# A change to a kernel

A Trainium2 kernel in raw Bass. Each change is traced through the code before it is run; then its result is given, and at the end why.

## The inputs

From the reference program:

~~~python
D_MODEL = 1024
BATCH = 1
SEQ = 512
DEPTH = 1
MEM_LEN = 256
D_MIX = D_MODEL
SSD_DIM = D_MIX // 2
SSD_HEAD_DIM = 64
SSD_HEADS = SSD_DIM // SSD_HEAD_DIM
SSD_GROUPS = 2
SSD_STATE = 64
CONV_K = 4
CHUNK = 128
SB_DIM = D_MIX - SSD_DIM
SB_HEAD_DIM = 64
SB_HEADS = SB_DIM // SB_HEAD_DIM
Q_BLOCK = 128
XA_HEADS = 4
XA_HEAD_DIM = 128
XA_DIM = XA_HEADS * XA_HEAD_DIM
D_FF = 4 * D_MODEL
EPS = 1e-5
GN = SSD_GROUPS * SSD_STATE
CONV_DIM = SSD_DIM + 2 * GN
IN_DIM = SSD_DIM + CONV_DIM + SSD_HEADS + 3 * SB_DIM
DEPTH_2 = 2
CHUNK_2 = 64
N_META = 16
N_MIXERS = 2
EPS_2 = 1e-6
GLA_HEADS = 4
GLA_KEY = D_MODEL // 2
GLA_DK = GLA_KEY // GLA_HEADS
GLA_DV = D_MODEL // GLA_HEADS
GLA_GATE_RANK = 16
GLA_TAU = 16.0
GLA_IN = 2 * GLA_KEY + 2 * D_MODEL
ATT_HEADS = 8
ATT_HEAD_DIM = D_MODEL // ATT_HEADS
KV_LATENT = 256
IDX_HEADS = 8
IDX_DIM = 64
TOPK_MAX = 256
DSA_IN = ATT_HEADS * ATT_HEAD_DIM + KV_LATENT + IDX_HEADS * IDX_DIM + IDX_DIM + IDX_HEADS
REL_BUCKETS = 32
def setup_inputs(seed=0):
    out = dict(first_inputs(seed))
    for name, value in second_inputs(seed + 1).items():
        if name != "x":
            out[name + "_2"] = value
    return out
def setup_inputs(seed=0):
    import zlib
    import numpy as np
    out = dict(_drawn_inputs(seed))
    spreads = {}
    factors = {'norm_xa_g': 8.0, 'norm_mem_g': 6.289, 'dsa_g_kv_2': 4.302}
    for name, (base, spread) in spreads.items():
        noise = np.random.default_rng([zlib.crc32(name.encode()), seed]).standard_normal(out[name].shape)
        drawn = base * np.exp(spread * noise) if base else spread * noise
        out[name] = __import__('jax').numpy.asarray(drawn.astype(out[name].dtype))
    for name, factor in factors.items():
        out[name] = (out[name] * factor).astype(out[name].dtype)
    return out
~~~

## The kernel

This version passes the check below. Parts that the changes do not touch are left out, as marked.

~~~python
from contextlib import ExitStack
import numpy as np
import concourse.bass as bass
from concourse import mybir
F32 = mybir.dt.float32
F32R = mybir.dt.float32r
ALU = mybir.AluOpType
ACT = mybir.ActivationFunctionType
AX = mybir.AxisListType
P = 128
D = 1024
KD = D // P
S1 = 512
META = 16
# ... lines 15 to 25 left out
UNIT = 2048
# ... lines 27 to 57 left out
        self.unit0, self.tile0 = unit0, tile0
# ... lines 59 to 62 left out
    def tile(self, j, m, i):
        n = self.tile0 + j * self.tpu + m
        return n % 2, n // 2 + i * self.tpu, n + 2 * i * self.tpu
# ... lines 66 to 93 left out
def build(nc, weights, x_t, mem_t, meta_t, cols, consts, w_a2b, rel_t, rel_dram, w_sums, out):
# ... lines 95 to 97 left out
    with ctx:
# ... lines 99 to 103 left out
        def sem(name):
            if name not in sems:
                sems[name] = ctx.enter_context(nc.semaphore(name))
            return sems[name]
        h = sb("h", [P, KD, T2])
        w_raw = sb("w_raw", [P, 2, UNIT])
        w_hi = sb("w_hi", [P, 2, UNIT], F32R)
        w_lo = sb("w_lo", [P, 2, UNIT], F32R)
# ... lines 112 to 116 left out
        tmp = sb("tmp", [P, 4, T2])
        squares = sb("squares", [P, 2, T2])
        scale_d = sb("scale_d", [P, T2])
# ... lines 120 to 143 left out
        lins = pb("lin", [P, 4, 512])
        lin = [lins[:, 0:2, :], lins[:, 2:4, :]]
# ... lines 146 to 195 left out
        v_hi = sb("v_hi", [P, KD, T2], F32R, scope=v_scope)
        v_lo = sb("v_lo", [P, KD, T2], F32R, scope=v_scope)
# ... lines 198 to 249 left out
        def link(eng, ins):
            name = f"{eng.engine.name}_chain"
            chains[name] = chains.get(name, 0) + 1
            ins.then_inc(sem(name), 1)
            eng.wait_ge(sem(name), chains[name])
# ... lines 255 to 266 left out
        def h_tile(k, n):
            return wide(h, k, n) if n == T2 else one(h, k, META, T2)
# ... lines 269 to 313 left out
        def sp_unit(sp, unit):
            s, q = unit % 2, quad_seq.get(unit)
            if unit > 1:
                sp.wait_ge(sem("w_lo_ready"), unit - 1)
# ... lines 318 to 324 left out
            if q:
                sp.wait_ge(sem("w_lo_ready"), quad_units[q - 1] + 1)
            sp.wait_ge(sem("sum_s4"), made)
            sp.dma_start(w_sum[:, :], w_sums[q][:, 0:3 * BLOCK_W]).then_inc(sem("quad_sums"), 16)
        def quad_hi(act, unit, part, tiles_before):
            q = quad_seq[unit]
            if part == 0:
                act.wait_ge(sem("lin_done"), tiles_before)
# ... lines 333 to 344 left out
                nc.scalar.activation(ws_hi[:, q % 2, :], w_sum[:, :], ACT.Copy).then_inc(sem("w_hi_ready"), 1)
        def quad_lo(dve, unit, part):
            q = quad_seq[unit]
            if part == 3:
                dve.wait_ge(sem("w_hi_ready"), unit + 1)
                nc.vector.tensor_tensor(ws_lo[:, q % 2, :], w_sum[:, :], ws_hi[:, q % 2, :].bitcast(F32), ALU.subtract)\
                    .then_inc(sem("w_lo_ready"), 1)
# ... lines 352 to 374 left out
        def split_hi(act, unit, i, tiles_before):
            s = unit % 2
            if not isinstance(tiles_before, int) or tiles_before:
                act.wait_ge(sem("lin_done"), tiles_before)
            act.wait_ge(sem(f"w_loaded{s}"), 16 * (unit // 2 + 1) + 16 * i)
            n = split_width(unit, i)
            nc.scalar.activation(w_hi[:, s, 0:n], w_raw[:, s, 0:n], ACT.Copy).then_inc(sem("w_hi_ready"), 1)
        def split_lo(dve, unit, i, does):
            s = unit % 2
            dve.wait_ge(sem("w_hi_ready"), unit + 1 + 2 * i)
            n = split_width(unit, i)
            does.tensor_tensor(w_lo[:, s, 0:n], w_raw[:, s, 0:n], w_hi[:, s, 0:n].bitcast(F32),
                               ALU.subtract).then_inc(sem("w_lo_ready"), 1)
        def next_hi(act, L, j, i):
            if L.last and 2 * i + j == L.units - 1:
                return
            split_hi(act, L.unit0 + j + 1, i, L.tile(j, 0, i)[2])
        def next_lo(dve, L, j, i, does=nc.vector):
            if L.last and 2 * i + j == L.units - 1:
                return
            split_lo(dve, L.unit0 + j + 1, i, does)
# ... lines 396 to 400 left out
        def pe_first_unit(pe, L, hi, lo, N):
            w = [t[:, 0, :].rearrange("p (k n) -> p k n", k=L.kc) for t in (w_hi, w_lo)]
            pe.wait_ge(sem("w_hi_ready"), 1)
            for p, (wp, xp_) in enumerate(((w[0], hi), (w[1], hi), (w[0], lo))):
                if p == 1:
                    pe.wait_ge(sem("w_lo_ready"), 1)
                for m in range(L.tpu):
                    for k in range(L.kc):
# ... lines 409 to 412 left out
                        last = nc.tensor.matmul(lin[m][:, 0, 0:L.n], wp[:, k, m * P:(m + 1) * P],
                                                xp_[:, k, 0:L.n], start=(k == 0 and p == 0),
                                                stop=(k == L.kc - 1 and p == 2))
                    if p == 2:
                        last.then_inc(sem("lin_done"), 1)
        def pe_linear(pe, L, hi, lo, first=0, ready=None, after=None, k_banks=1, between=None, first_unit=0,
                      deep=False):
            def unit(j, i):
# ... lines 421 to 423 left out
                s = (L.unit0 + j) % 2
                pe.wait_ge(sem("w_lo_ready"), L.unit0 + j + 1 + 2 * i)
# ... lines 426 to 431 left out
                w = [t[:, s, :].rearrange("p (k n) -> p k n", k=L.kc) if L.kc != 6 else
                     t[:, s, 0:6 * 256].rearrange("p (k n) -> p k n", k=6) for t in (w_hi, w_lo)]
                for m in range(L.tpu):
                    slot, before, _ = L.tile(j, m, i)
# ... lines 436 to 442 left out
                    for half_n, k in order:
                        if waits and half_n == 0:
                            ready(k)
                        for p, (wp, xp_) in enumerate(((w[0], hi), (w[0], lo), (w[1], hi))):
                            if L.token_major:
                                a = xp_[:, k, starts[m]:starts[m] + P]
                                if width > 512:
                                    nc.tensor.matmul(lin[slot][:, 1, :], a, wp[:, k, 512:width],
                                                     start=(k == 0 and p == 0), stop=(k == L.kc - 1 and p == 2))
                                o, b = lin[slot][:, 0, 0:min(width, 512)], wp[:, k, 0:min(width, 512)]
                            else:
                                n = HALF if L.n == T2 else L.n
                                group = L.kc // k_banks
                                o = lin[slot][:, half_n + k // group + spare % 2, 0:n]
                                a = wp[:, k, m * P:(m + 1) * P]
                                b = xp_[:, k, first + half_n * n:first + half_n * n + n]
# ... lines 459 to 464 left out
                    last.then_inc(sem("lin_done"), 1)
# ... lines 466 to 471 left out
        def pe_first_pair(pe, L, hi, lo, ready):
            pe.wait_ge(sem("w_lo_ready"), L.unit0 + 1)
            w = [t[:, L.unit0 % 2, :].rearrange("p (k n) -> p k n", k=L.kc) for t in (w_hi, w_lo)]
            def step(m, k):
                slot = L.tile(0, m, 0)[0]
                for x in range(2):
                    for p, (wp, xp_) in enumerate(((w[0], hi), (w[0], lo), (w[1], hi))):
                        mm = nc.tensor.matmul(lin[slot][:, x, 0:HALF], wp[:, k, m * P:m * P + P],
                                              xp_[:, k, x * HALF:x * HALF + HALF],
                                              start=(k == 0 and p == 0), stop=(k == L.kc - 1 and p == 2))
                return mm
            for m in range(2):
                slot, taken, _ = L.tile(0, m, 0)
                pe.wait_ge(sem(f"lin_taken{slot}"), taken)
                for k in range(L.kc - 1):
                    if m == 0:
                        ready(k)
                    step(m, k)
            ready(L.kc - 1)
            for m in range(2):
                step(m, L.kc - 1).then_inc(sem("lin_done"), 1)
        def act_evacuate(act, L, tile, after=None):
            def unit(j, i):
                next_hi(act, L, j, i)
                for m in range(L.tpu):
                    do_at(after, 2 * i + j, m)
                    slot, _, n = L.tile(j, m, i)
                    act.wait_ge(sem("lin_done"), n + 1)
                    tile(j, i, m, slot).then_inc(sem(f"lin_taken{slot}"), 1)
            for_units(act, L, unit, after is not None)
        def act_splits(act, L, after=None):
# ... lines 503 to 507 left out
        def dve_splits(dve, L, does=nc.vector, after=None):
            def unit(j, i):
                next_lo(dve, L, j, i, does)
# ... lines 511 to 513 left out
        def next_splits_after(eng, L):
            u = L.unit0 + 2
            eng.wait_ge(sem(f"w_loaded{u % 2}"), 16 * (u // 2 + 1))
        def dve_evacuate(dve, L, tile, after=None):
            def unit(j, i):
                next_lo(dve, L, j, i)
                if after is not None and is_first(j, i):
                    after()
                for m in range(L.tpu):
                    slot, _, n = L.tile(j, m, i)
                    dve.wait_ge(sem("lin_done"), n + 1)
# ... lines 525 to 528 left out
        def dve_residual(dve, L, scale=None, N=None, after=None, scale2=None, after_first=None, splits_from=0):
            base = KD * residual_layers.index(L.name)
            def unit(j, i):
                if not (is_first(j, i) and splits_from):
                    next_lo(dve, L, j, i)
                if after is not None and is_first(j, i):
                    after()
                for m in range(L.tpu):
                    slot, before, n = L.tile(j, m, i)
                    t, par = (2 * i + j) * L.tpu + m, (j * L.tpu + m) % 2
                    ht = h_tile(t, L.n)
                    dve.wait_ge(sem("lin_done"), n + 1)
                    if scale is None:
                        nc.vector.tensor_tensor(ht, ht, psum_tile(slot, L.n), ALU.add)\
                            .then_inc(sem(f"lin_taken{slot}"), 1)
                        dve.wait_ge(sem(f"lin_taken{slot}"), before + 1)
                        nc.vector.engine_nop().then_inc(sem("h_added"), 1)
                    elif scale2 is not None:
                        halves = tmp[:, 2, 0:L.n], tmp[:, 3, 0:L.n]
                        nc.vector.tensor_tensor(halves[0], lin[slot][:, 0, 0:L.n], scale, ALU.mult)
                        nc.vector.tensor_tensor(halves[1], lin[slot][:, 1, 0:L.n], scale2, ALU.mult)\
                            .then_inc(sem(f"lin_taken{slot}"), 1)
                        dve.wait_ge(sem(f"lin_taken{slot}"), before + 1)
                        link(dve, nc.vector.tensor_tensor(halves[0], halves[0], halves[1], ALU.add))
                        nc.vector.tensor_tensor(ht, ht, halves[0], ALU.add).then_inc(sem("h_added"), 1)
                        dve.wait_ge(sem("h_added"), base + t + 1)
                    else:
                        out_t = like_psum(tmp[:, 2 + par, 0:L.n], L.n)
                        nc.vector.tensor_tensor(out_t, psum_tile(slot, L.n), like_psum(scale, L.n), ALU.mult)\
                            .then_inc(sem(f"lin_taken{slot}"), 1)
                        dve.wait_ge(sem(f"lin_taken{slot}"), before + 1)
                        nc.vector.tensor_tensor(ht, ht, out_t, ALU.add).then_inc(sem("h_added"), 1)
                        dve.wait_ge(sem("h_added"), base + t + 1)
                    if N is not None and N.hi is not None:
                        dve_operand(dve, N, t)
                if after_first is not None and is_first(j, i):
                    after_first()
            for_units(dve, L, unit, N is not None)
        def act_mix_output(act):
            base = KD * residual_layers.index(WB.name)
            nc.scalar.preload_act_table(ACT.Sqrt)
            next_hi(act, WB, 0, 0)
            act_root(act, l_sb)
# ... lines 572 to 578 stand in the diff
            next_lo(dve, WB, 0, 0)
# ... lines 580 to 595 stand in the diff
            base = KD * residual_layers.index(L.name)
            def unit(j, i):
                if not (is_first(j, i) and splits_from):
                    next_hi(act, L, j, i)
                if after is not None and is_first(j, i):
                    after()
                for m in range(L.tpu):
                    t, par = (2 * i + j) * L.tpu + m, (j * L.tpu + m) % 2
                    act.wait_ge(sem("h_added"), base + t + 1)
# ... lines 605 to 607 left out
        class LaterNorm:
            def __init__(self, n, eps, first, tile, gain, hi, lo, slots=(0,), square_scale=None, tokens=(),
                         k=KD, to=None, bank=0, roots=None, quad=False):
                self.k, self.to = k, scale_d if to is None else to
# ... lines 612 to 621 left out
            def wait_operand(self, eng, k):
                eng.wait_ge(sem("operand_lo"), self.tiles0 + k + 1)
# ... lines 624 to 637 left out
        def dve_quad_sums(dve, N, j):
# ... lines 639 to 643 left out
            nc.vector.tensor_tensor(t4, t4, t2, ALU.add).then_inc(sem("quad_raw"), 1)
# ... lines 645 to 661 left out
        def pool_final(pool):
# ... lines 663 to 665 left out
            for t in range(KD - 1):
# ... lines 667 to 669 left out
                nc.gpsimd.tensor_tensor(acc, acc, tmp[:, t % 2, 0:S1], ALU.add).then_inc(sem("square_added"), 1)
            pool.wait_ge(sem("square_root"), l_fin.roots0 + 2)
            pool.wait_ge(sem("out_gained"), KD)
            for t in (KD - 2, KD - 1):
                nc.gpsimd.tensor_tensor(h[:, t, META:T2], h[:, t, META:T2], scale_d[:, 0:S1], ALU.mult)\
                    .then_inc(sem("out_pool"), 1)
        def pe_final(pe):
            last = (KD - 1) % 2
            def keep_clock(times):
                for _ in range(times):
                    nc.tensor.matmul(lins[:, 1, 0:S1], w_hi[:, 0, 0:P], x_hi[:, 0, 0:S1], start=True, stop=True)
# ... lines 681 to 692 left out
            for bank in (0, 1):
                nc.tensor.matmul(lins[:, bank, 0:S1], const("ones"), tmp[:, 2, 0:S1], start=True, stop=True)\
                    .then_inc(sem("square_sums"), 1)
        def act_final(act):
# ... lines 697 to 701 left out
            nc.scalar.activation(scale_d[:, 0:S1], lins[:, 1, 0:S1], ACT.Copy).then_inc(sem("square_root"), 1)
        def dve_final(dve):
# ... lines 704 to 710 left out
            for t in range(0, KD - 2, 2):
                dve.wait_ge(sem("out_gained"), t + 2)
                nc.vector.tensor_tensor(h[:, t:t + 2, META:T2], h[:, t:t + 2, META:T2],
                                        lins[:, 0:1, 0:S1].broadcast_to([P, 2, S1]), ALU.mult)\
# ... lines 715 to 726 left out
        def pool_squares(pool, N, sums_before):
# ... lines 728 to 731 left out
            with pool.Fori(0, N.k * len(N.slots) // 2) as i:
                for s in range(2):
# ... lines 734 to 737 left out
                    nc.gpsimd.tensor_tensor(acc, acc, tmp[:, s, 0:N.n], ALU.add).then_inc(sem("square_added"), 1)
        def dve_squares(dve, N):
            for t in range(N.k):
# ... lines 741 to 743 left out
                nc.vector.tensor_tensor(acc, acc, tmp[:, t % 2, 0:N.n], ALU.add).then_inc(sem("square_added"), 1)
        TOKEN_SUMS = 300
        def pe_squares(pe, N):
            pe.wait_ge(sem("square_added"), N.added0 + N.k * len(N.slots))
            for q, slot in enumerate(reversed(N.slots)):
# ... lines 749 to 756 left out
                for x, (t0, _) in enumerate(N.tokens):
# ... lines 758 to 766 left out
        def act_root(act, N):
# ... lines 768 to 770 left out
            if len(N.slots) == 2:
                whole, tok = sums_of(N, 1)
                nc.scalar.activation(half(scale_d[:, :]), whole, ACT.Copy, scale=EPS2)
# ... lines 774 to 809 left out
        class Norm:
# ... lines 811 to 819 left out
            def sem(self, what):
                return sem(f"norm_{what}")
            def wait(self, eng, what, n):
                eng.wait_ge(self.sem(what), self.base[what] + n)
# ... lines 824 to 909 left out
        l_xa = LaterNorm(S1, EPS1, 0, tile_of(h, S1, META), gain_of("g_xa"), *v_parts(S1))
# ... lines 911 to 919 left out
        Z, XBC, DT, Q, K, V = (layer[n] for n in ("z", "xbc", "dt", "q", "k", "v"))
        XK, XV, WA, WB, XQ, XO = (layer[n] for n in ("xk", "xv", "w_out_a", "w_out_b", "xq", "xo"))
        def act_projections(act):
# ... lines 923 to 929 left out
            def softplus():
                slot, before, _ = DT.tile(0, 0, 0)
# ... lines 932 to 964 left out
        def dve_projections(dve):
            def scaled(t):
                return nc.vector.tensor_tensor(t, t, scale_d[:, 0:S1], ALU.mult)
            def conv(t):
                slot, before, _ = XBC.tile(t // 2 % 2, t % 2, t // 4)
# ... lines 970 to 990 left out
            slot, _, n = DT.tile(0, 0, 0)
            dve.wait_ge(sem("lin_done"), n + 1)
# ... lines 993 to 1155 left out
        def dve_ssd_out(dve, c):
# ... lines 1157 to 1173 left out
            nc.vector.engine_nop().then_inc(sem("ssd_state"), 1)
# ... lines 1175 to 1214 left out
        def pool_stick_zeros(pool):
            pool.wait_ge(sem("dt_tok_ready"), 1)
            for hd in range(2):
                _, other, s = sb_halves(hd)
# ... lines 1219 to 1222 left out
        def sb_logits(pe, hd):
# ... lines 1224 to 1227 left out
            _, _, s = sb_halves(hd)
# ... lines 1229 to 1241 left out
        def pe_stick(pe):
# ... lines 1243 to 1261 left out
            def weights_of(unit, kc):
                pe.wait_ge(sem("w_lo_ready"), unit + 1)
# ... lines 1264 to 1278 left out
            def memory_values(u, m):
                w, o = weights_of(XV.unit0 + u, 8), bank(XV_FILL[u])[:, m * 256:m * 256 + 256]
                for k in range(KD):
                    for q, (wp, xp_) in enumerate(((w[0], x_hi), (w[0], x_lo), (w[1], x_hi))):
                        mm = nc.tensor.matmul(o, memory_part(xp_, k)[:, m * P:m * P + P], wp[:, k, :],
# ... lines 1284 to 1290 left out
            def mixed(t):
                w, o = weights_of(WA.unit0 + t // 4, 4), bank(WA_FILL + t)
                for k in range(4):
                    if t == 0:
                        l_ssd.wait_operand(pe, k)
                    for r, (wp, xp_) in enumerate(((w[0], x_hi), (w[0], x_lo), (w[1], x_hi))):
                        mm = nc.tensor.matmul(o, wp[:, k, t % 4 * P:t % 4 * P + P], xp_[:, k, 0:S1],
# ... lines 1298 to 1324 left out
        def act_stick(act):
# ... lines 1326 to 1330 left out
            def next_unit(hd):
                if hd == 0:
                    split_hi(act, XK.unit0 + 1, 0, V.tiles_end)
                elif hd < 5 or hd == 6:
                    unit, done = {1: (XV.unit0, 1), 2: (XV.unit0 + 1, 2), 3: (WA.unit0, 3), 4: (WA.unit0 + 1, 5),
                                  6: (WB.unit0, 9)}[hd]
# ... lines 1337 to 1353 left out
            def ssd_root():
                act.wait_ge(sem("fill_done"), SUM_FILL + 1)
                for x, done in enumerate(("square_sums", "fill_taken")):
# ... lines 1357 to 1389 left out
        def dve_stick(dve):
            def stays(hd):
# ... lines 1392 to 1394 left out
                nc.vector.scalar_tensor_tensor(stay[:, :], sb_whole(hd), 0.0, stay_e[:, :], ALU.max, ALU.add)\
# ... lines 1396 to 1400 left out
            def output(t):
                dve.wait_ge(sem("sb_pv"), 2 * t + 2)
                nc.vector.tensor_copy(o_t[:, t, :], lin[1][:, 1, :]).then_inc(sem("sb_out"), 1)
                dve.wait_ge(sem("sb_out"), t + 1)
            def memory_keys(u):
# ... lines 1406 to 1408 left out
                nc.vector.tensor_tensor(xk_t[:, 2 * u:2 * u + 2, :], fill_bank.rearrange("p (a n) -> p a n", a=2),
                                        scale_d[:, 0:MEM].unsqueeze(1).broadcast_to([P, 2, MEM]), ALU.mult)\
# ... lines 1411 to 1428 left out
            for hd in range(8):
# ... lines 1430 to 1437 left out
                if hd in (0, 1, 2, 3, 4, 6):
                    split_lo(dve, XK.unit0 + (hd if hd < 5 else 5) + 1, 0, nc.vector)
# ... lines 1440 to 1451 left out
                        dve_operand(dve, l_ssd, t)
            output(3)
            dve_operand(dve, l_sb, 3)
            dve.wait_ge(sem("mixed_added"), KD)
        def cross_logits(hd, t, n=1):
            if hd % 2 == 0:
                return aux[:, t // 2, t % 2 * MEM:(t % 2 + n) * MEM]
            return lins[:, 1 + t // 2 * 2, t % 2 * MEM:(t % 2 + n) * MEM]
        def cross_out(hd):
# ... lines 1461 to 1466 stand in the diff
                slot, before, _ = XQ.tile(t // 2, m, 0)
# ... lines 1468 to 1475 stand in the diff
                mm.then_inc(sem("lin_done"), 1)
            def logits(hd):
                slot, before, _ = XQ.tile(hd // 2, hd % 2, 0)
                pe.wait_ge(sem(f"lin_taken{slot}"), before + 1)
                if hd >= 2:
                    pe.wait_ge(sem("xa_exp"), hd - 1)
                for t in range(4):
                    mm = nc.tensor.matmul(cross_logits(hd, t), xq_t[:, hd, t * P:t * P + P], xk_t[:, hd, :],
# ... lines 1484 to 1502 left out
            def output(t, heads):
                unit, m = XO.unit0 + t // 4, t % 4
                w = [x[:, unit % 2, :].rearrange("p (k n) -> p k n", k=4) for x in (w_hi, w_lo)]
                slot, before, _ = XO.tile(t // 4, m, 0)
                pe.wait_ge(sem("w_lo_ready"), unit + 1)
                pe.wait_ge(sem(f"lin_taken{slot}"), before)
                for k in heads:
                    pe.wait_ge(sem("xa_lo"), max(k + 1, 2))
                    for p, (wp, xp_) in enumerate(((w[0], x_hi), (w[0], x_lo), (w[1], x_hi))):
                        mm = nc.tensor.matmul(lin[slot][:, 0, :], wp[:, k, m * P:m * P + P], xp_[:, k, 0:S1],
# ... lines 1513 to 1521 stand in the diff
            turn(0)
            logits(2)
            query(3)
            turn(1)
            logits(3)
            mix(0)
            mix(1)
            turn(2)
# ... lines 1530 to 1541 left out
        def act_cross(act):
# ... lines 1543 to 1559 left out
            next_hi(act, XQ, 0, 0)
            act_root(act, l_xa)
            nc.scalar.preload_act_table(ACT.Exp)
            next_hi(act, XQ, 1, 0)
# ... lines 1564 to 1572 left out
            split_hi(act, XO.unit0 + 1, 0, XQ.tiles_end)
# ... lines 1574 to 1576 left out
        def dve_cross(dve):
            def taken(t):
                slot, _, n = XQ.tile(t // 2, t % 2, 0)
                dve.wait_ge(sem("lin_done"), n + 1)
                nc.vector.tensor_tensor(xq_t[:, t, :], lin[slot][:, 0, :], scale_d[:, 0:S1], ALU.mult)\
# ... lines 1582 to 1587 left out
                link(dve, ins)
                nc.vector.tensor_scalar(x_stat[:, hd, 1, :], x_stat[:, hd, 0, :], -XA_SCALE, None, ALU.mult)\
                    .then_inc(sem("xa_max"), 1)
            def normalized(hd):
                dve.wait_ge(sem("xa_exp"), hd + 1)
                link(dve, nc.vector.reciprocal(x_stat[:, hd, 0, :], x_stat[:, hd, 2, :]))
                nc.vector.tensor_tensor(xp[:, hd % 2, :, :], xp[:, hd % 2, :, :],
                                        spread(x_stat[:, hd, 0, :], [P, 4, MEM]), ALU.mult).then_inc(sem("xa_p"), 1)
            def output_lo(hd):
# ... lines 1597 to 1607 stand in the diff
            maxima(1)
            maxima(2)
            normalized(1)
            taken(3)
            normalized(2)
            maxima(3)
            output_lo(0)
            output_lo(1)
            normalized(3)
            split_lo(dve, XO.unit0 + 1, 0, nc.vector)
# ... lines 1618 to 1626 left out
        QUAD_BANK = {"p1": (aux, 0), "p6": (aux, 1), "p2": (aux, 2), "p4": (lins, 0), "p5": (lins, 1), "p7": (lins, 2),
                     "p3": (lins, 3)}
        def quad_order(L):
            return ("p1", "p2", "p6", "p7", "p5") + (("p4", "p3") if L.tile0 % 2 == 0 else ("p3", "p4"))
        def quad_done(L, t, product):
            return 6 * quad_seq[L.unit0 + t] + quad_order(L).index(product) + 1
        def pe_quad_unit(pe, L, t):
            n, hf, unit = L.n, L.n // 2, L.unit0 + t
# ... lines 1635 to 1637 left out
            for name in quad_order(L):
# ... lines 1639 to 1641 left out
                elif name == "p6":
                    pe.wait_ge(sem("quad_lo"), N.quads0 + 4)
                    pe.wait_ge(sem("w_lo_ready"), unit + 1)
                if bank is lins:
# ... lines 1646 to 1648 left out
                for k in range(4):
# ... lines 1650 to 1652 left out
                    else:
                        w = [x[:, s, c0:c0 + P] for x in (w_hi, w_lo)]
                    if name in ("p1", "p2", "p3"):
                        kk, x0 = {"p1": (k, 0), "p2": (4 + k, 0), "p3": (4 + k, hf)}[name]
                        x = [v[:, kk, x0:x0 + hf] for v in (v_hi, v_lo)]
                    else:
                        x = [v[:, ("p5", "p4", "p6", "p7").index(name), k, 0:hf] for v in (vt_hi, vt_lo)]
                    for p, (wp, xp_) in enumerate(((w[0], x[0]), (w[0], x[1]), (w[1], x[0]))):
                        mm = nc.tensor.matmul(bank[:, b, 0:hf], wp, xp_, start=(k == 0 and p == 0),
                                              stop=(k == 3 and p == 2))
                if name == quad_order(L)[-1]:
                    mm.then_inc(sem("lin_done"), 2)
# ... lines 1665 to 1668 left out
        def wait_product(eng, L, t, product):
            if product == quad_order(L)[-1]:
                eng.wait_ge(sem("lin_done"), L.tile(t % 2, 0, t // 2)[2] + 2)
# ... lines 1672 to 1677 left out
        def dve_quad_top(dve, L, t):
            hf = L.n // 2
            wait_product(dve, L, t, "p6")
            dve.wait_ge(sem("quad_copy"), quad_seq[L.unit0 + t] + 1)
            nc.vector.tensor_tensor(tmp[:, 0:2, 0:hf], spread_row(tmp[:, 0, hf:2 * hf]), aux[:, 1:3, 0:hf], ALU.add)\
                .then_inc(sem("quad_top"), 1)
        def dve_quad_mid(dve, L, t):
            unit, hf, n = L.unit0 + t, L.n // 2, L.n
            wait_product(dve, L, t, "p5")
            dve.wait_ge(sem("quad_top"), quad_seq[unit] + 1)
            nc.vector.tensor_tensor(tmp[:, 0:2, hf:n], spread_row(tmp[:, 0, 0:hf]), lins[:, 1:3, 0:hf], ALU.subtract)\
                .then_inc(sem("quad_mid"), 1)
        def dve_quad_second_row(dve, L, t):
            unit, hf, n = L.unit0 + t, L.n // 2, L.n
            wait_product(dve, L, t, "p4")
            dve.wait_ge(sem("quad_mid"), quad_seq[unit] + 1)
            return nc.vector.tensor_tensor(tmp[:, 2, 0:n].rearrange("p (x n) -> p x n", x=2),
                                           lins[:, 0:2, 0:hf], spread_row(tmp[:, 1, hf:n]), ALU.subtract)
        def dve_quad_first_row(dve, L, t):
            hf, n = L.n // 2, L.n
            wait_product(dve, L, t, "p3")
            dve.wait_ge(sem("quad_mid"), quad_seq[L.unit0 + t] + 1)
            return nc.vector.tensor_tensor(tmp[:, 3, hf:n], tmp[:, 0, hf:n], lins[:, 3, 0:hf], ALU.add)
        def next_quad_hi(act, L, t, *parts):
            for part in parts:
                if t + 1 in L.quads:
                    quad_hi(act, L.unit0 + t + 1, part, L.tile(t % 2, 0, t // 2)[2])
                elif part == 1:
                    next_hi(act, L, t % 2, t // 2)
        def next_quad_lo(dve, L, t, *parts):
            for part in parts:
                if t + 1 in L.quads:
                    quad_lo(dve, L.unit0 + t + 1, part)
                elif part == 1:
                    next_lo(dve, L, t % 2, t // 2)
        UP_SUMS = {0: (0,), 1: (1, 2), 2: (3,)}
        UP_PARTS = {1: (0,), 2: (1, 2)}
        def act_relu2(act, L, after=None):
            base = hidden0[L.name]
            def relu(t, m):
                slot, _, n = L.tile(t % 2, m, t // 2)
                act.wait_ge(sem("lin_done"), n + 1)
                nc.scalar.activation(tmp[:, m, 0:S1], psum_tile(slot, S1), ACT.Relu).then_inc(sem(f"lin_taken{slot}"), 1)
            def high(t, m):
                k = 2 * t + m
                act.wait_ge(sem("u_made"), base + k + 1)
# ... lines 1724 to 1760 left out
        def dve_relu2(dve, L, after=None):
            base = hidden0[L.name]
            def squared(t, m):
                slot, before, _ = L.tile(t % 2, m, t // 2)
# ... lines 1765 to 1767 left out
            def low(t, m):
                k = 2 * t + m
                dve.wait_ge(sem("u_hi"), base + k + 1)
                nc.vector.tensor_tensor(one(u_lo, k, 0, S1), tmp[:, 3 - m if t in L.quads else 2 + m, 0:S1],
                                        one(u_hi, k, 0, S1).bitcast(F32), ALU.subtract).then_inc(sem("u_lo"), 1)
            def quad_squared(t):
                slot, before, _ = L.tile(t % 2, 0, t // 2)
                other, other_before, _ = L.tile(t % 2, 1, t // 2)
# ... lines 1776 to 1783 left out
            def quad_low(t):
                for m in range(2):
                    low(t, m)
                dve.wait_ge(sem("u_lo"), base + 2 * t + 2)
                if t + 1 not in L.quads:
                    nc.vector.engine_nop().then_inc(sem(f"lin_taken{L.tile(t % 2, 1, t // 2)[0]}"), 1)
            for t in range(L.units):
# ... lines 1791 to 1800 left out
                if t in L.quads:
                    dve_quad_top(dve, L, t)
                    next_quad_lo(dve, L, t, 3)
                    slot, before, _ = L.tile(t % 2, 0, t // 2)
# ... lines 1805 to 1892 left out
        def pe_gla_projections(pe):
            pe_linear(pe, GQ, v_hi, v_lo, ready=lambda k: l_mix0.wait_operand(pe, k),
# ... lines 1895 to 1923 left out
        def pe_gates(pe):
# ... lines 1925 to 1936 left out
            def step(c):
                n, r0, rows = GCHUNK[c]
                t0 = TOK[n][0] + r0
                if c + 1 < len(GCHUNK):
                    new(c + 1)
                else:
                    pe.wait_ge(sem("gla_state"), 4 * c + 4)
                if c >= 2:
                    pe.wait_ge(sem("gla_out"), c - 1)
                for f in range(8):
                    mm = nc.tensor.matmul(aux[:, 2 + c % 2, f * 64:f * 64 + rows],
                                          gla_s[:, c % 2, f // 2, (f % 2) * P:(f % 2) * P + P],
                                          gq_t[:, f // 2, t0:t0 + rows], start=True, stop=True)
                mm.then_inc(sem("gla_read"), 1)
# ... lines 1951 to 1977 left out
        def act_gates(act):
# ... lines 1979 to 1985 left out
            def silu(t):
                slot, before, _ = GR.tile(t // 2 % 2, t % 2, t // 4)
# ... lines 1988 to 2031 left out
        def dve_gates(dve):
# ... lines 2033 to 2058 left out
            for t in range(KD):
# ... lines 2060 to 2067 left out
                slot, _, n = GR.tile(t // 2 % 2, t % 2, t // 4)
                dve.wait_ge(sem("lin_done"), n + 1)
# ... lines 2070 to 2077 left out
        def act_swiglu(act, L, after=None):
            base, silu0 = hidden0[L.name], hidden0[L.name] - hidden0["up0a"]
# ... lines 2080 to 2084 left out
            def high(t):
                act.wait_ge(sem("u_made"), base + t + 1)
# ... lines 2087 to 2114 left out
        def dve_swiglu(dve, L, after=None):
            base, silu0, hf = hidden0[L.name], hidden0[L.name] - hidden0["up0a"], L.n // 2
            u = tmp[:, 2, 0:L.n]
            N, part_a = NORM_OF[L.name[0:3]], L.name[3] == "a"
            def gate(t):
                slot, _, n = L.tile(t % 2, 0, t // 2)
                dve.wait_ge(sem("lin_done"), n + 1)
# ... lines 2122 to 2125 left out
                nc.vector.engine_nop().then_inc(sem("gate_made"), 1)
            def quad_gate(t):
                slot, before, _ = L.tile(t % 2, 1, t // 2)
# ... lines 2129 to 2135 left out
            def made(t):
                slot, _, n = L.tile(t % 2, 1, t // 2)
# ... lines 2138 to 2141 left out
                dve.wait_ge(sem("lin_done"), n + 1)
                nc.vector.tensor_tensor(like_psum(u, L.n), like_psum(tmp[:, 0, 0:L.n], L.n), psum_tile(slot, L.n),
                                        ALU.mult).then_inc(sem("u_made"), 1)
            def low(t):
                slot, before, _ = L.tile(t % 2, 1, t // 2)
                dve.wait_ge(sem("u_hi"), base + t + 1)
# ... lines 2148 to 2154 left out
            for t in range(L.units):
# ... lines 2156 to 2172 left out
                if t in L.quads:
                    slot, before, _ = L.tile(t % 2, 0, t // 2)
# ... lines 2175 to 2194 left out
        def pe_swiglu(pe, n, N):
            for part in "abc":
                up = layer[f"up{n}{part}"]
                def u_ready(k, up=up):
                    k = k + 1 if k in up.quads and k + 1 in up.quads else k
                    slot, before, _ = up.tile(k % 2, 1, k // 2)
                    pe.wait_ge(sem(f"lin_taken{slot}"), before + 1)
                first = part == "a"
                pe_linear(pe, up, v_hi, v_lo, ready=(lambda k: N.wait_operand(pe, k)) if first else None,
# ... lines 2204 to 2220 left out
        KW, QI, C_, AQ, DK, DV, AOUT = (layer[n] for n in ("kw", "qi", "c", "aq", "dk", "dv", "a_out"))
# ... lines 2222 to 2232 left out
        STEPS = [(n, hd) for n in TILES for hd in range(8)]
# ... lines 2234 to 2243 left out
        def pe_index(pe):
            def between(m, half_n, k):
                step = (2 * m + half_n) * KD + k
# ... lines 2247 to 2252 left out
                if step >= 2:
                    pe.wait_ge(sem("index_relu"), step - 1)
# ... lines 2255 to 2260 left out
        def act_index(act):
            for step, (n, hd) in enumerate(STEPS):
                act.wait_ge(sem("index_dot"), step + 1)
                if step >= 4:
                    act.wait_ge(sem("index_added"), step - 3)
                nc.scalar.activation(as_bank(tmp[:, step % 4, 0:KEYS[n]], n), index_banks(step), ACT.Relu,
                                     scale=IDX_SCALE).then_inc(sem("index_relu"), 1)
        def dve_index(dve):
# ... lines 2269 to 2274 left out
            for step, (n, hd) in enumerate(STEPS):
                s, r, w = scores_of(n), tmp[:, step % 4, 0:KEYS[n]], wi_tok[:, n - 1, hd:hd + 1]
                dve.wait_ge(sem("index_relu"), step + 1)
                if hd == 0:
                    ins = nc.vector.tensor_scalar(s, r, w, None, ALU.mult)
                else:
                    dve.wait_ge(sem("index_added"), step)
# ... lines 2282 to 2285 left out
            step = len(STEPS)
            dve.wait_ge(sem("index_added"), step)
# ... lines 2288 to 2359 left out
        def pe_first_logits(pe):
            slot, before, _ = AQ.tile(0, 0, 0)
            pe.wait_ge(sem(f"lin_taken{slot}"), before + 1)
            slot, before, _ = DK.tile(0, 0, 0)
# ... lines 2364 to 2520 left out
        def act_dsa_projections(act):
# ... lines 2522 to 2524 left out
            act.wait_ge(sem("lin_done"), n + 1)
            nc.scalar.activation(half(wi_row[:, :]), lin[slot][64:72, :, 0:HALF], ACT.Copy, scale=W_IDX_SCALE)\
# ... lines 2527 to 2529 left out
            for u in range(2):
                next_hi(act, QI, u, 0)
                for m in range(2):
                    t = 2 * u + m
                    slot, _, n = QI.tile(u, m, 0)
                    act.wait_ge(sem("lin_done"), n + 1)
                    nc.scalar.activation(qi_parts[0:64, 2 * t, :], lin[slot][0:64, 0, :], ACT.Copy)
                    nc.scalar.activation(qi_parts[64:128, 2 * t + 1, :], lin[slot][64:128, 0, :], ACT.Copy)\
                        .then_inc(sem("qi_hi"), 1)
        def dve_dsa_projections(dve):
            next_lo(dve, KW, 0, 0)
            dve_root(dve, l_mix1)
            slot, _, n = KW.tile(0, 0, 0)
            dve.wait_ge(sem("lin_done"), n + 1)
            dve.wait_ge(sem("wi_row"), 1)
            for r in (0, 64):
                ins = nc.vector.tensor_tensor(half(ki_t[r:r + 64, :]), lin[slot][0:64, :, 0:HALF],
                                              half(scale_d[0:64, :]), ALU.mult)
# ... lines 2548 to 2551 left out
            def qi_lo(j, i, m, slot):
                t = 2 * (2 * i + j) + m
                dve.wait_ge(sem("qi_hi"), t + 1)
                nc.vector.tensor_tensor(qi_parts[64:128, 2 * t, :], lin[slot][0:64, 0, :],
                                        qi_parts[0:64, 2 * t, :].bitcast(F32), ALU.subtract)
                return nc.vector.tensor_tensor(qi_parts[0:64, 2 * t + 1, :], lin[slot][64:128, 0, :],
                                               qi_parts[64:128, 2 * t + 1, :].bitcast(F32), ALU.subtract)
            dve_evacuate(dve, QI, qi_lo)
        def dve_latent(dve, m):
            slot, _, n = C_.tile(0, m, 0)
            dve.wait_ge(sem("lin_done"), n + 1)
            nc.vector.tensor_tensor(half(c_t[:, m, :]), psum_tile(slot, T2), half(scale_d[:, :]), ALU.mult)\
                .then_inc(sem(f"lin_taken{slot}"), 1)
        def pool_stick(pool):
# ... lines 2566 to 2568 left out
            def add_square(N, t):
# ... lines 2570 to 2572 left out
                nc.gpsimd.tensor_tensor(acc, acc, tmp[:, t % 2, 0:N.n], ALU.add).then_inc(sem("square_added"), 1)
# ... lines 2574 to 2619 left out
        def _(sp):
            sp.dma_start(w_raw[:, 0, :], weights[0]).then_inc(sem("w_loaded0"), 16)
# ... lines 2622 to 2636 left out
        def _(act):
# ... lines 2638 to 2656 left out
            nc.scalar.activation(v_hi[:, :, 0:META], meta_tile(2), ACT.Copy).then_inc(sem("meta_hi"), 1)
# ... lines 2658 to 2679 left out
        def _(pool):
            pool.dma_start(rel_row[:, :], rel_t).then_inc(sem("rel_loaded"), 16)
            pool_distance_bias(pool)
            pool_quad_base(pool, "ff1", *"abcd")
            pool.wait_ge(sem("conv_sum"), 6)
            pool.dma_start(mem_in[:, :, :], mem_t).then_inc(sem("mem_loaded"), 16)
            pool_quad_pairs(pool, "ff1")
            pool_stick_zeros(pool)
            pool_squares(pool, l_mem, 0)
            pool_quad_triples(pool, "ff1")
# ... lines 2690 to 2695 stand in the diff
            pool_quad_triples(pool, "up0")
            pool_quad_fours(pool, "up0")
            pool_quad_base(pool, "up1", *"abc")
            pool_squares(pool, l_mix0, l_mix0.idx)
            pool_quad_pairs(pool, "up1")
            pool_quad_triples(pool, "up1")
            next_splits_after(pool, GR)
            dve_splits(pool, GR, nc.gpsimd)
            pool_gates(pool)
# ... lines 2705 to 2718 left out
        def _(dve):
# ... lines 2720 to 2750 left out
            nc.vector.tensor_reduce(squares[:, 1, 0:META], meta_tile(3).rearrange("p k t -> p t k"), AX.X, ALU.add)
            dve.wait_ge(sem("meta_hi"), 1)
            link(dve, nc.vector.tensor_tensor(v_lo[:, :, 0:META], meta_tile(2), v_hi[:, :, 0:META].bitcast(F32),
# ... lines 2754 to 2772 left out
        def _(pe):
# ... lines 2774 to 2787 left out
            pe_linear(pe, KW, v_hi, v_lo, ready=lambda k: l_mix1.wait_operand(pe, k),
                      after={(0, 0): lambda: pe_squares(pe, l_mix1)})
            pe_linear(pe, QI, v_hi, v_lo, first=META)
            pe_index_weights(pe)
            pe_linear(pe, C_, v_hi, v_lo, between=pe_index(pe))
            pe_linear(pe, AQ, v_hi, v_lo, first=META,
# ... lines 2794 to 2898 left out
    out = nc.dram_tensor("out_t", (P, KD, S1), F32, kind="ExternalOutput").ap()
# ... lines 2900 to 2904 left out
~~~

## The check

Each version is built for the chip and then run in the instruction-level simulator with its race detector on. The run must end, and the outputs must be finite and agree with the reference within bounds. A version can fail by a data race, a semaphore race, a deadlock, NaN or inf, wrong values, a read of memory that it has not written, or a refusal by the build. The simulator fills memory that was never written with NaN and refuses most reads of bytes that still belong to an earlier tile.

## Change 1, to the kernel above

~~~diff
--- before.py
+++ after.py
@@ -572,7 +572,7 @@
             for t in range(KD):
                 act.wait_ge(sem("h_added"), base + t + 1)
                 act_operand(act, l_xa, t, t % 2)
-                if t == 4:
+                if t == 2:
                     next_hi(act, WB, 1, 0)
         def dve_mix_output(dve):
             base = KD * residual_layers.index(WB.name)
@@ -580,16 +580,15 @@
             dve_root(dve, l_sb)
             for t in range(KD):
                 slot, before, n = WB.tile(t // 4, t % 4, 0)
-                ht, out_t = h_tile(t, S1), tmp[:, 2 + t % 2, 0:S1]
+                ht, out_t = h_tile(t, S1), lin[slot][:, t // 2 % 2, 0:S1]
                 dve.wait_ge(sem("lin_done"), n + 1)
-                nc.vector.tensor_tensor(out_t, lin[slot][:, t // 2 % 2, 0:S1], scale_d[:, 0:S1], ALU.mult)\
-                    .then_inc(sem(f"lin_taken{slot}"), 1)
+                link(dve, nc.vector.tensor_tensor(out_t, out_t, scale_d[:, 0:S1], ALU.mult))
+                nc.vector.tensor_tensor(ht, ht, out_t, ALU.add).then_inc(sem(f"lin_taken{slot}"), 1)
                 dve.wait_ge(sem(f"lin_taken{slot}"), before + 1)
-                nc.vector.tensor_tensor(ht, ht, out_t, ALU.add).then_inc(sem("h_added"), 1)
-                dve.wait_ge(sem("h_added"), base + t + 1)
+                nc.vector.engine_nop().then_inc(sem("h_added"), 1)
                 if t:
                     dve_operand(dve, l_xa, t - 1)
-                if t == 5:
+                if t == 3:
                     next_lo(dve, WB, 1, 0)
             dve_operand(dve, l_xa, KD - 1)
         def act_residual(act, L, N, after=None, splits_from=0):
@@ -1461,6 +1460,28 @@
             return (lins[:, 0, :], lins[:, 2, :], aux[:, 0, :], aux[:, 1, :])[hd]
         def pe_cross(pe):
             w_unit = XQ.unit0
+            def first_queries():
+                w = [x[:, w_unit % 2, :].rearrange("p (k n) -> p k n", k=KD) for x in (w_hi, w_lo)]
+                def step(m, k):
+                    slot = XQ.tile(0, m, 0)[0]
+                    for p, (wp, xp_) in enumerate(((w[0], v_hi), (w[0], v_lo), (w[1], v_hi))):
+                        mm = nc.tensor.matmul(lin[slot][:, 0, :], wp[:, k, m * P:m * P + P], xp_[:, k, 0:S1],
+                                              start=(k == 0 and p == 0), stop=(k == KD - 1 and p == 2))
+                    return mm
+                pe.wait_ge(sem("w_lo_ready"), w_unit + 1)
+                for m in range(2):
+                    slot, before, _ = XQ.tile(0, m, 0)
+                    pe.wait_ge(sem(f"lin_taken{slot}"), before - 1)
+                    for k in range(4):
+                        if m == 0:
+                            l_xa.wait_operand(pe, k)
+                        step(m, k)
+                for k in range(4, KD):
+                    l_xa.wait_operand(pe, k)
+                    for m in range(2):
+                        mm = step(m, k)
+                        if k == KD - 1:
+                            mm.then_inc(sem("lin_done"), 1)
             def query(t):
                 unit, m = w_unit + t // 2, t % 2
                 w = [x[:, unit % 2, :].rearrange("p (k n) -> p k n", k=KD) for x in (w_hi, w_lo)]
@@ -1468,8 +1489,6 @@
                 pe.wait_ge(sem("w_lo_ready"), unit + 1)
                 pe.wait_ge(sem(f"lin_taken{slot}"), before)
                 for k in range(KD):
-                    if t == 0:
-                        l_xa.wait_operand(pe, k)
                     for p, (wp, xp_) in enumerate(((w[0], v_hi), (w[0], v_lo), (w[1], v_hi))):
                         mm = nc.tensor.matmul(lin[slot][:, 0, :], wp[:, k, m * P:m * P + P], xp_[:, k, 0:S1],
                                               start=(k == 0 and p == 0), stop=(k == KD - 1 and p == 2))
@@ -1513,9 +1532,10 @@
                                               start=(k == 0 and p == 0), stop=(k == 3 and p == 2))
                 if heads[-1] == 3:
                     mm.then_inc(sem("lin_done"), 1)
-            query(0)
+            first_queries()
             pe_squares(pe, l_xa)
-            query(1)
+            for _ in range(14):
+                nc.tensor.matmul(lins[:, 1, 0:S1], v_hi[:, 0, 0:P], v_hi[:, 0, 0:S1], start=True, stop=True)
             logits(0)
             query(2)
             logits(1)
@@ -1597,11 +1617,11 @@
                 dve.wait_ge(sem("xa_hi"), hd + 1)
                 nc.vector.tensor_tensor(x_lo[:, hd, 0:S1], cross_out(hd), x_hi[:, hd, 0:S1].bitcast(F32), ALU.subtract)\
                     .then_inc(sem("xa_lo"), 1)
-            next_lo(dve, XQ, 0, 0)
             dve_root(dve, l_xa)
             taken(0)
             taken(1)
             maxima(0)
+            dve.wait_ge(sem("w_lo_ready"), XQ.unit0 + 2)
             next_lo(dve, XQ, 1, 0)
             normalized(0)
             taken(2)
@@ -2690,6 +2710,7 @@
             pool_stick(pool)
             pool_quad_fours(pool, "ff1")
             pool_squares(pool, l_xa, l_ssd.idx + 1)
+            next_lo(pool, XQ, 0, 0, nc.gpsimd)
             pool_squares(pool, l_ff, l_ff.idx)
             pool_quad_base(pool, "up0", *"abc")
             pool_quad_pairs(pool, "up0")
~~~

### Trace

1. The hunks, in order.
- `act_mix_output`: the split of WB's second successor unit moves from `t == 4` to `t == 2` (`w_hi`, `w_hi_ready`, a wait on `lin_done`).
- `dve_mix_output`: the product goes back in place into the PSUM bank instead of `tmp[:, 2 + t % 2]`. `lin_taken` moves to the add, `h_added` moves to an `engine_nop`, and the lo split moves from `t == 5` to `t == 3`.
- `pe_cross`: new `first_queries`, with two interleaved groups in `lin[slot][:, 0, :]` and a wait for `before - 1`.
- `query`: the `t == 0` operand waits go.
- The call order changes: both queries come before `pe_squares`, then 14 matmuls write `lins[:, 1, 0:S1]`.
- `dve_cross`: the lo split of `XQ.unit0 + 1` leaves VectorE, and a wait on `w_lo_ready` is added.
- Pool: that lo split is added after `pool_squares(pool, l_xa, ...)`.

2. Earlier hi split. Does it overwrite weights still in use? `next_hi(act, WB, 1, 0)` calls `split_hi` for `WB.unit0 + 2`, the same parity as `WB.unit0`, with `tiles_before = WB.tile(1, 0, 0)[2]`. The consumer's `t // 4, t % 4` gives four tiles per unit, so the wait is `lin_done >= tile0 + 4`. All matmuls of unit 0 are then complete. The wait depends on the argument, not on where the call stands.

3. Can that wait block a cycle? ACT stands after operand 2, waiting for PE tile 3. Tile 3 shares its slot with tile 1, so at most it needs tile 1 taken. VectorE takes tile 1 and then does operand 0, whose hi ACT issued earlier. At VectorE's `t = 3`, the `lin_done` wait is itself `tile0 + 4`, and `dve_operand(..., 2)` needs the operand ACT made before its split. `next_lo` then waits for `w_hi_ready`, which ACT can deliver. The SP load of that raw unit needs `w_lo_ready >= WB.unit0 + 1`, long past. No cycle.

4. In-place product. For t = 0, `out_t` is bank 0 of its slot; t = 2 uses bank 1; t = 4 uses bank 0 again. Each VectorE instruction has one PSUM input (`out_t`) and one SBUF input (`scale_d` or `ht`), and the write is fp32. The Trainium skill's PSUM page allows one PSUM tensor input and 4-byte writes. The second instruction reads what the first wrote: `link` puts an increment and a wait between them, which the VectorE page requires since a DRAIN does not make this safe.

5. Could TensorE write that bank while VectorE is there? Tile t + 2 in the same slot uses the other bank. Tile t + 4 uses the same one and needs tile t taken. `lin_taken` is now attached to the add, the last access of the bank, so releasing is no earlier than the last read.

6. `h_added`. The add increments `lin_taken`, VectorE waits `before + 1`, and the nop then increments `h_added`. Counts stay one per tile, so `base + t + 1` still holds for ACT at t = 0, 4 and 7. `dve_operand(l_xa, t - 1)` reads h after the previous trip's `lin_taken` wait; the final `KD - 1` call follows trip 7's wait. The removed `h_added` wait on VectorE is replaced.

7. `first_queries`, bank reuse. XQ's first two tiles follow WB's eight: tile m has the slot of WB tiles 4 + m and 6 + m. `before` includes 6 + m; `before - 1` includes 4 + m only. WB 4 and 5 used bank `4 // 2 % 2 = 0`; 6 and 7 used bank 1. The queries write bank 0, so they need exactly 4 + m. VectorE may still be in bank 1 of the slot, a different bank. Closed by `out_t = lin[slot][:, t // 2 % 2, 0:S1]`.

8. Accumulation. m = 0 runs k = 0..3, then m = 1 runs k = 0..3, then k = 4..7 alternate. The slots differ, so the banks differ (`lins` 0 and 2) and one `start` cannot clear the other's bits. Starts occur at `k == 0 and p == 0` only. Operand waits for 0..3 happen in m = 0, which precedes m = 1 on the queue. `lin_done` rises twice at k = 7, m = 0 first, matching `taken(0)` and `taken(1)`.

9. The 14 filler matmuls write `lins[:, 1]`, bank 1 of slot 0, last held by WB tile 6 or 7. `before - 1` does not cover that tile. Is it otherwise ordered? `l_xa.wait_operand(pe, 7)` waits for `operand_lo` of the last tile, produced by `dve_operand(dve, l_xa, KD - 1)`, after VectorE's `lin_taken` wait of trip 7. So all bank 1 reads are finished. `taken(0)` and `taken(1)` read bank 0 of each slot.

10. Could the square sums of `l_xa` sit in bank 1? `pe_squares`' output line is left out. In `pe_linear(pe, KW, ...)` the same routine runs right after a T2-wide unit that occupies both banks of a slot, so its sums with the default placement are expected outside `lins`. `logits(1)` later overwrites bank 1 with its own start, on the same engine. `v_hi[:, 0]` is written and already waited for.

11. `logits(0)` no longer has query 1 before it, but waits `lin_taken` at `before + 1`, so `taken(0)` has passed and the square sums were consumed. `query(2)` waits for its slot and `w_lo_ready`.

12. Pool split. `next_lo(pool, XQ, 0, 0, nc.gpsimd)` waits `w_hi_ready >= XQ.unit0 + 2`. All three operands are SBUF, legal for GpSimd. ACT's corresponding split waited for `lin_done >= XQ.tile0`, so WB's reads of that `w_lo` half are over. The raw half is held until `w_lo_ready` counts this split.

13. Here two engines increment `w_lo_ready`. Can Pool's increment arrive before VectorE's for `XQ.unit0`? VectorE's split is at t = 3; ACT's split of the next unit needs all WB tiles done, and tile 7 needs tile 3 or tile 5 taken. Pool also first finishes squares of all eight tiles, which follow `h_added` of tiles 4..7, issued behind that split. The PSUM page states VectorE's queue is strict FIFO, so those come after it. The next VectorE increment is behind `dve.wait_ge(sem("w_lo_ready"), XQ.unit0 + 2)`. Both sides are ordered.

14. Deadlock with Pool: it needs ACT's `next_hi(act, XQ, 0, 0)`, which stands before `act_root`; that waits for PE's WB tiles and for the load of its raw unit. VectorE waits for Pool after `maxima(0)`, and Pool does not need anything VectorE does after that point.

15. Forecast: the change holds. The riskiest access is the filler write into bank 1, closed by the operand wait for k = 7; next is the shared `w_lo_ready`, closed by VectorE's added wait and Pool's late place. What remains uncertain is the left-out bank of the square sums.

Verdict before the run: it passes the check (chance of passing: 80 in 100).

### Result

The version passed the check. It also gave the right result on a Trainium2 chip.

## Why change 1 passed

A near version failed with a data race:

~~~text
RaceCondition: Single-core race (core 0)
WRITE(w_hi) without proper synchronization with prior op READ(w_hi) which is PE instruction #1529, but this WRITE is only synchronized with PE instructions through #1515.
Prior Instruction I-9180 :  PE Matmult out=[dt.float32@lin_set+512:[[2048, 128], [1, 512]]] in=[dt.float32r@v_hi_set:[[4224, 128], [1, 512]], dt.float32r@w_hi_set:[[4096, 128], [1, 128]]] start_tensor_calc=True stop_tensor_calc=True tile_size=(128, 128) tile_position=(0, 0) 
[cut]
~~~

From that version to this one:

~~~diff
--- before.py
+++ after.py
@@ -1536,5 +1536,5 @@
             pe_squares(pe, l_xa)
             for _ in range(14):
-                nc.tensor.matmul(lins[:, 1, 0:S1], w_hi[:, w_unit % 2, 0:P], v_hi[:, 0, 0:S1], start=True, stop=True)
+                nc.tensor.matmul(lins[:, 1, 0:S1], v_hi[:, 0, 0:P], v_hi[:, 0, 0:S1], start=True, stop=True)
             logits(0)
             query(2)
~~~

The easiest place to break is the filler loop after `pe_squares(pe, l_xa)`: 14 new matmuls that raise no semaphore, placed behind the increments of `lin_done`. Whatever they read must not be rewritten by an engine that waits only for `lin_done`.

In this version both operands are `v_hi[:, 0, ...]`, so the weight halves are last read by the matmuls that the increments cover. The near version's operand was `w_hi[:, w_unit % 2, 0:P]`. ACT's `next_hi(act, XQ, 1, 0)` rewrites that half for `XQ.unit0 + 2`, waiting for `lin_done` at `XQ.tile(1, 0, 0)[2]`, which the last matmuls of `first_queries` satisfy. The fillers come later.

The message fits: the prior read is a PE matmul writing `lin_set+512`, bank 1, from `v_hi_set` and `w_hi_set`, and the write knows PE only through #1515 while the read is #1529, 14 further on. The writer is cut from the message; it is likely that activation. The rule, from the message: the write to `w_hi` must be synchronised with the prior read. From the code, `lin_done` covers nothing issued after its increment.

The fillers' output in bank 1 is kept safe by `l_xa.wait_operand(pe, k)` at k = 7, behind VectorE's last add.

The trace in hindsight. The forecast was right. Step 9 closes the fillers' output bank, but no step asks who rewrites what the fillers read, the point on which the near version failed; here `v_hi[:, 0, 0:P]` answers it. Step 7 holds: for bank 0 the queries need exactly tile 4 + m taken, and `lin_taken` at `before - 1` gives that; the wait at k = 7 behind tile 7's add is for the operand, not for this bank. Step 11 is false in "no longer has query 1 before it": `first_queries` computes both queries ahead of `logits(0)`; query 1 has only moved in front of `pe_squares`. Step 10 rested on the left-out output line of `pe_squares` and guessed from `KW`; the pass settles only that this run showed no conflict there. Steps 4, 5, 12 and 13 hold: `link`, the moved `lin_taken`, ACT's `lin_done` wait, Pool's late place and VectorE's added `w_lo_ready` wait close their risks. The chip run gave the right result.

To carry over. When matmuls that raise no semaphore are added behind a counted one, check for each operand they read whether its next writer waits only for that earlier count.
